# A change to a kernel

A Trainium2 kernel in raw Bass. Each change is traced through the code before it is run; then its result is given, and at the end why.

## The inputs

From the reference program:

~~~python
D_MODEL = 1024
BATCH = 1
SEQ = 128
DEPTH = 2
DEC_BATCH = 1
DEC_SEQ = 256
PAST_LEN = 128
GRID_W = 64
N_MIXERS = 2
N_HY = (DEPTH + 1) // 2
N_RG = DEPTH // 2
HY_ORDER = 2
HY_SHORT = 3
FILTER_BANDS = 16
FILTER_EMB = 1 + 2 * FILTER_BANDS
FILTER_HIDDEN = 64
FILTER_EPS = 1e-6
MIN_DECAY = math.log(1e-2) / 0.3
MAX_DECAY = math.log(1e-2) / 1.5
D_RNN = D_MODEL
RG_BLOCK = 256
RG_NBLOCKS = D_RNN // RG_BLOCK
RG_CONV = 4
RG_C = 8.0
N_EXPERTS = 16
N_GROUPS = 4
EXPERTS_PER_GROUP = N_EXPERTS // N_GROUPS
TOP_K = 2
D_EXPERT = 1024
MOE_BLOCK = 128
NORM_EPS = 1e-6
kernel_name = 'hybrid_hyena_rglru_moe_diffusion_step'
~~~

The reference program's inputs, by name, type and shape:

~~~text
x_prompt: float32 [1, 128, 1024]
x_sample: float32 [1, 256, 1024]
state_rglru: float32 [1, 1, 2, 1024]
c: float32 [1, 1024]
c_ctx: float32 [1024]
ada_w: float32 [2, 1024, 6144]
ada_b: float32 [2, 6144]
norm_mix: float32 [2, 1024]
norm_moe: float32 [2, 1024]
norm_final: float32 [1024]
hy_w_in: float32 [1, 1024, 3072]
hy_b_in: float32 [1, 3072]
hy_conv_w: float32 [1, 3, 3072]
hy_conv_b: float32 [1, 3072]
hy_f_w1: float32 [1, 33, 64]
hy_f_b1: float32 [1, 64]
hy_f_freq: float32 [1, 64]
hy_f_w2: float32 [1, 64, 64]
hy_f_b2: float32 [1, 64]
hy_f_w3: float32 [1, 64, 4096]
hy_f_skip: float32 [1, 2, 1024]
hy_w_out: float32 [1, 1024, 1024]
hy_b_out: float32 [1, 1024]
rg_w_in: float32 [1, 1024, 2048]
rg_b_in: float32 [1, 2048]
rg_conv_w: float32 [1, 4, 1024]
rg_conv_b: float32 [1, 1024]
rg_wa: float32 [1, 2, 4, 256, 256]
rg_ba: float32 [1, 2, 1024]
rg_wx: float32 [1, 2, 4, 256, 256]
rg_bx: float32 [1, 2, 1024]
rg_lambda: float32 [1, 2, 1024]
rg_w_out: float32 [1, 1024, 1024]
rg_b_out: float32 [1, 1024]
router_w: float32 [1024, 16]
router_bias: float32 [16]
moe_w1: float32 [2, 16, 1024, 1024]
moe_w3: float32 [2, 16, 1024, 1024]
moe_w2: float32 [2, 16, 1024, 1024]
~~~

## The kernel

This version passes the check below. Parts that the changes do not touch are left out, as marked.

~~~python
from contextlib import ExitStack
import collections
import math
import numpy as np
import concourse.bass as bass
from concourse import mybir
F32 = mybir.dt.float32
BF16 = mybir.dt.bfloat16
I32 = mybir.dt.int32
PE = mybir.EngineType.PE
ALU = mybir.AluOpType
ACT = mybir.ActivationFunctionType
AX = mybir.AxisListType.X
P = 128
D = 1024
KD = D // P
CTX, LAT, GRID = 128, 256, 64
N = CTX + LAT
NT = N // P
TILES = ((0,), (1, 2))
HALF = 512
# ... lines 22 to 29 left out
EXTRA = 32
# ... lines 31 to 41 left out
BA, BX, ST, NMIX, NMOE = 0, 16, 32, 48, 64
# ... lines 43 to 53 left out
def constants():
# ... lines 55 to 69 left out
    for name, n in (("lat", LAT), ("ctx", CTX)):
        k = np.arange(n) if n == CTX else np.concatenate([np.arange(0, n, 2), np.arange(n - 1, 0, -2)])
        sign = (-1.0) ** k
        at = np.pi * (2 * k[None, :] + 1) * (2 * np.arange(n)[:, None] + 1) / (4 * n)
        plus, minus = np.cos(at) + sign * np.sin(at), np.cos(at) - sign * np.sin(at)
# ... lines 75 to 80 left out
        at = np.pi * (2 * k[None, :] + 1) * filter_times(n)[:, None] / (2 * n)
        lag.insert(0, np.stack([np.cos(at), -sign * np.sin(at)], 1).reshape(n // P, P, 2 * P).transpose(1, 0, 2)
# ... lines 83 to 129 left out
PIECE = 2048
ADA = LAYERS * 24
X_AT, A_AT, FIRST_AT = (0, 1), (2, 3, 14), (2, 3, 14, 7, 8, 9, 0, 1)
# ... lines 133 to 144 left out
def plan():
# ... lines 146 to 149 left out
    for kind, n in stream():
        at = FIRST_AT[n] if kind == "ada" and n < 8 else A_AT[(n - 8) % 3] if kind == "ada" else \
            X_AT[n % 2] if kind == "in" else (A_AT + X_AT)[n]
        take((kind, n), f"piece{at}")
# ... lines 154 to 164 left out
def pool_plan():
# ... lines 166 to 181 left out
    for u, (engine, key) in enumerate(order):
# ... lines 183 to 186 left out
def program(nc, A, y_prompt, y_sample, new_state):
    where, (pool, pool_order, pool_count) = plan(), pool_plan()
    with ExitStack() as ctx:
# ... lines 190 to 192 left out
        def S(name):
            if name not in sems:
                sems[name] = ctx.enter_context(nc.semaphore(name))
            return sems[name]
# ... lines 197 to 202 left out
        misc = sb("misc", [P, KD * N])
# ... lines 204 to 211 left out
        VT = sb("VT", [P, 4, P])
# ... lines 213 to 216 left out
        PS = ctx.enter_context(nc.psum_tensor("PS", [P, 8, HALF], F32))
# ... lines 218 to 239 left out
        def tok3(at):
            return halves[:, at:at + NT * HALF].rearrange("p (t c) -> p t c", t=NT)
# ... lines 242 to 252 left out
        f_abs = [region[:, 0:T5].rearrange("p (t c) -> p t c", t=NT)
                 for region in (acc[:, :], h[:, :, :].rearrange("p t d -> p (t d)"))]
# ... lines 255 to 265 left out
        def cut(region, at, n):
            return region[:, at:at + n]
# ... lines 268 to 274 left out
        streams = ((0, slice(0, CTX)), (1, slice(CTX, N)))
# ... lines 276 to 278 left out
        Xpick = cut(misc, 1088, NT * EXTRA).rearrange("p (t r) -> p t r", t=NT)
        Xgpick = cut(misc, 1184, NT * P).rearrange("p (t r) -> p t r", t=NT)
        Xxg = cut(misc, 1568, 256)
        XxT = cut(misc, 1824, 256).rearrange("p (c m) -> p c m", m=P)
        XgpT = cut(misc, 2080, N)
        Xhid = cut(misc, 2464, 256)
        XhidT = cut(pre[:, :, :].rearrange("p a n -> p (a n)"), 0, 256).rearrange("p (c m) -> p c m", m=P)
        Xyo = cut(misc, 2720, 256)
        def gate_set(at):
            return [halves[:, at + 768 * i:at + 768 * i + 768].rearrange("p (c n) -> p c n", c=2) for i in range(4)]
# ... lines 289 to 296 left out
        def _(sp):
# ... lines 298 to 315 left out
            def k_piece(key, k):
                at = int(where[key][0][5:]) * PIECE
                return halves[:, at:at + PIECE].rearrange("p (k n) -> p k n", k=k)
# ... lines 319 to 338 left out
            for l in range(LAYERS):
                if l:
# ... lines 341 to 343 left out
                    for q, name in enumerate(("rg_wa", "rg_wx")):
# ... lines 345 to 406 left out
        def _(act):
# ... lines 408 to 417 left out
            def emptied(key, dst):
                u = pool[key][0]
                act.wait_ge(S("pl_mm"), u + 1)
                a.activation(dst, PS[:, 3 + u % 5, 0:dst.shape[1]], ACT.Copy).then_inc(S("pl_act"), 1)
# ... lines 422 to 427 left out
                act.wait_ge(S("f_red"), i + 1)
                a.activation(dst, f_arg[0:parts, :], ACT.Sin).then_inc(S("f_sin"), 1)
            def squares(tag, ks, sem=None, value=0):
                for n, k in enumerate(ks):
                    if sem is not None:
                        act.wait_ge(S(sem), value + n)
                    a.activation(h_ch[:, k, :], xc[:, k, :], ACT.Square).then_inc(S("sq"), 1)
            argument(0, 64)
            sine(0, 64, f_h1)
            argument(1, P)
            sine(1, P, stack[:, 0, :])
            act.wait_ge(S("f_sin"), 2)
            a.activation(stack[0:64, 1, :], stack[0:64, 0, :], ACT.Copy)
            a.activation(stack[64:P, 1, :], stack[64:P, 0, :], ACT.Copy, scale=-1.0).then_inc(S("f_stack"), 1)
            def norm_root(tag):
                act.wait_ge(S("ss_mm"), tag + 1)
                a.activation(rs, PS[:, NORM_BANK[tag], 0:96], ACT.Sqrt, bias=eps, scale=1.0 / D).then_inc(S("rms"), 1)
            def modulate(tag, ks):
                l = tag // 2
                sh = SH2 if tag % 2 else SH1
                act.wait_ge(S("modA"), tag + 1)
                for k in ks:
                    act.wait_ge(S("nrm"), before("nrm", tag) + k + 1)
                    for s, cs in streams:
                        ins = a.activation(hT3[:, k, cs], hT3[:, k, cs], ACT.Identity,
                                           bias=MOD[:, l, 8 * sh + k, s:s + 1], scale=MODA[:, tag, k, s:s + 1])
                    ins.then_inc(S("hT_act"), 1)
            def table(function):
                a.activation(small[:, 99:100], eps, function).then_inc(S("table"), 1)
            def norm(tag, sem, value):
                if tag:
                    table(ACT.Sqrt)
                squares(tag, NORM_ORDER[tag], sem, value)
                norm_root(tag)
                if tag % 2 == 0:
                    modulate(tag, range(BY_ACT))
            def expert_layer(l):
                with act.Fori(0, NE // UNROLL) as group:
                    for r in range(UNROLL):
                        e = group * UNROLL + r
                        extra = act.value_load(counts_i[0:1, bass.ds(e, 1)], min_val=0, max_val=NX)
                        done = act.value_load(counts_i[0:1, NE:][0:1, bass.ds(e, 1)], min_val=0, max_val=2 * LAYERS * NX)
                        act.wait_ge(S("w1_mm"), before("w1_mm", l) + e + 1)
                        a.activation(hid, PS[:, 2, :], ACT.Sigmoid).then_inc(S("sig"), 1)
# ... lines 472 to 487 stand in the diff
                        if r:
                            with act.If(group < NE // UNROLL - 1):
                                for i, bank in enumerate(TOKEN_BANKS):
                                    act.wait_ge(S("xT_mm"), before("xT_mm", l) + 2 * group + i + 3)
                                    a.activation(xT[:, i, :, :], PS[:, bank, :].rearrange("p (c m) -> p c m", m=P), ACT.Copy) \
                                        .then_inc(S("xT"), 1)
                        if r:
                            act.wait_ge(S("gpT_mm"), before("gpT_mm", l) + group + 1)
                            act.wait_ge(S("c_mm"), SPREAD + before("c_mm", l) + 8 * group)
                            a.activation(gpT, PS[:, 3, 0:N], ACT.Copy).then_inc(S("gpT"), 1)
                        act.wait_ge(S("w2_mm"), before("w2_mm", l) + e + 1)
                        act.wait_ge(S("c_mm"), SPREAD + before("c_mm", l) + 8 * group)
                        a.activation(yo[1][BASE * r:BASE * r + BASE, :], PS[BASE:2 * BASE, 6, :], ACT.Copy) \
                            .then_inc(S("yo_act"), 1)
            def spectrum(i):
                for ft in (0, 2):
                    for r in range(2):
                        emptied(("K", i, ft, r), spec[i][r][:, ft, :])
            def filter_abs(i):
                act.wait_ge(S("pl_dve"), pool["rows", i, NT - 1, 1][2])
                if i:
                    act.wait_ge(S("pl_mm"), pool["sums", i - 1][0] + 1)
                a.activation(fab, fb, ACT.Abs).then_inc(S("f_abs"), 1)
                a.activation(f_abs[i // 2], fa, ACT.Abs).then_inc(S("f_abs"), 1)
            def ada_rows(g):
                act.wait_ge(S("ada_mm"), 8 * g + 8)
                if g:
                    act.wait_ge(S("pl_mm"), pool["mod", g - 1][0] + 1)
                a.activation(RG, PS[:, 2, :], ACT.Copy).then_inc(S("rows_ev"), 1)
            def in_tile(ct):
                act.wait_ge(S("in_mm0"), ct + 1)
                if ct >= 2:
                    act.wait_ge(S("cv_done0"), ct - 1)
                a.activation(pre[:, ct % 2, :], PS[:, ct % 2, 0:N], ACT.Identity,
                             bias=VT[:, 0, HB + ct:HB + ct + 1]).then_inc(S("in_ev0"), 1)
                act.wait_ge(S("in_ev0"), ct + 1)
                dst = (acc_ch, h_ch, misc3)[ct // 8][:, ct % 8, :]
                a.activation(dst, pre[:, ct % 2, :], ACT.Identity, bias=VT[:, 0, HCB + ct:HCB + ct + 1],
                             scale=VT[:, 0, HW + 24 + ct:HW + 25 + ct]).then_inc(S("cv_mid0"), 1)
            def skip(i):
                n, hh = i // 2, i % 2
                act.wait_ge(S("pl_mm"), pool["z", i, NT - 1][0] + 1)
                for b in range(4):
                    ct = 4 * hh + b
                    a.activation(zf[hh][:, b, :], zf[hh][:, b, :], ACT.Copy,
# ... lines 533 to 646 left out
            for l in range(LAYERS):
# ... lines 648 to 653 left out
                def token_tile(n):
                    i = TOKEN_ORDER[n]
                    act.wait_ge(S("tok_mm"), before("tok_mm", l) + n + 1)
                    a.activation(h[:, i // 2, i % 2 * HALF:i % 2 * HALF + HALF].rearrange("p (k c) -> p k c", k=4),
                                 PS[:, 2 + i, :].rearrange("p (c k) -> p k c", k=4), ACT.Copy).then_inc(S("tok"), 1)
                act.wait_ge(S("bias_mm"), l + 1)
                a.activation(bias_col, PS[:, 4, 0:2], ACT.Copy).then_inc(S("bias_ev"), 1)
                act.wait_ge(S("raw_mm"), l + 1)
                a.activation(pre[:, 0, :], PS[:, 5, 0:N], ACT.Copy).then_inc(S("raw_ev"), 1)
# ... lines 663 to 669 left out
                for i, bank in enumerate(TOKEN_BANKS):
                    act.wait_ge(S("xT_mm"), before("xT_mm", l) + i + 1)
                    a.activation(xT[:, i, :, :], PS[:, bank, :].rearrange("p (c m) -> p c m", m=P), ACT.Copy) \
# ... lines 673 to 693 left out
        def _(pe):
            def mm(out, lhsT, rhs, start, stop):
                return nc.tensor.matmul(out, lhsT, rhs, start=start, stop=stop)
            def tr(out, in_):
                n = in_.shape[0]
                return nc.tensor.transpose(out, in_, ident[0:n, 0:n])
# ... lines 700 to 702 left out
            def piece(key):
                sem, use = where[key]
                pe.wait_ge(S(sem), 16 * use)
                at = int(sem[5:]) * PIECE
                return halves[:, at:at + PIECE]
            def ada(*pieces):
                for n in pieces:
# ... lines 710 to 712 left out
                    for j in range(4):
                        last = mm(PS[32 * j:32 * j + 32, 2, :], cT[:, k, :], w[:, HALF * j:HALF * j + HALF],
# ... lines 715 to 722 left out
            def mod_columns(g):
                bank = take(("mod", g))
                pe.wait_ge(S("rows_ev"), g + 1)
                for c in range(4):
                    last = tr(PS[:, bank, P * c:P * c + P], RG[:, P * c:P * c + P])
                last.then_inc(S("pl_mm"), 1)
            def filter_rows(i):
                n, hh = i // 2, i % 2
                for t in range(NT):
                    for s in range(2):
                        bank = take(("rows", i, t, s))
                        mm(PS[:, bank, :], stack[:, s, P * t:P * t + P], w3[:, n, HALF * hh:HALF * hh + HALF],
                           True, True).then_inc(S("pl_mm"), 1)
            def spectrum(i):
                lat = lags[:, 2 * CTX:].rearrange("p (k r f) -> p k r f", k=2, r=2)
                pe.wait_ge(S("pl_dve"), pool["rows", i, NT - 1, 1][2])
                for r, src in enumerate((fa, fb)):
                    bank = take(("K", i, 0, r))
                    mm(PS[:, bank, :], lags[:, CTX * r:CTX * r + CTX], src[:, 0, :], True, True).then_inc(S("pl_mm"), 1)
                for r, src in enumerate((fa, fb)):
                    for k in (1, 0):
                        bank = take(("K", i, 1 + k, r))
                        mm(PS[:, bank, :], lat[:, k, r, :], src[:, 1 + k, :], True, True).then_inc(S("pl_mm"), 1)
            def filter_sums(i):
                pe.wait_ge(S("f_rows"), i + 1)
                bank = take(("sums", i))
                for b in range(4):
                    cs = slice(P * b, P * b + P)
                    mm(PS[:, bank, 64 * b:64 * b + 32], fab[:, 0, cs], ones[:, 0:32], True, True)
                    mm(PS[:, bank, 64 * b + 32:64 * b + 64], fab[:, 1, cs], ones[:, 0:32], True, False)
                    last = mm(PS[:, bank, 64 * b + 32:64 * b + 64], fab[:, 2, cs], ones[:, 0:32], False, True)
                last.then_inc(S("pl_mm"), 1)
            def z_rows(i):
                pe.wait_ge(S("fold"), i + 1)
                for t in range(NT):
                    bank = take(("z", i, t))
                    for b in range(4):
                        last = tr(PS[:, bank, P * b:P * b + P], zf[i % 2][:, b, P * t:P * t + P])
                    last.then_inc(S("pl_mm"), 1)
            def transform(i, *fts):
                lat = const("fwd_lat").rearrange("p (r f) -> p r f", r=2)
                pe.wait_ge(S("pl_act"), pool["z", i, NT - 1][2])
                for ft in fts:
                    for r in range(2):
                        bank = take(("Z", i, ft, r))
                        if ft == 0:
                            ins = mm(PS[:, bank, :], const("fwd_ctx")[64 * r:64 * r + 64, :],
                                     z_tok[64 * r:64 * r + 64, 0, :], True, True)
                        else:
                            ins = mm(PS[:, bank, :], lat[:, r, P * (ft - 1):P * ft], z_tok[:, 1 + r, :], True, True)
                        ins.then_inc(S("pl_mm"), 1)
            def inverse(i):
# ... lines 775 to 777 left out
                for b in range(4):
                    bank = take(("y", i, b))
                    cs = slice(P * b, P * b + P)
                    for r in range(2):
                        mm(PS[:, bank, 64 * r:64 * r + 64], spec[i][r][:, 0, cs], ctx_[:, r, :], True, True)
                        for k in range(2):
                            last = mm(PS[:, bank, CTX + P * r:CTX + P * r + P], spec[i][r][:, 1 + k, cs],
                                      lat[:, 2 * r + k, :], k == 0, k == 1)
                    last.then_inc(S("pl_mm"), 1)
            def spin(n, source=None, bank=0):
                rows = VT[:, :, :].rearrange("p a b -> p (a b)") if source is None else source
                for _ in range(n):
                    mm(PS[:, bank, :], ident if source is None else source[:, 0:P], rows, True, True)
# ... lines 791 to 793 left out
            mm(PS[0:64, 1, 0:N], f_w1, features, True, True).then_inc(S("f_mm"), 1)
            def norm_sums(tag):
                for n, k in enumerate(NORM_ORDER[tag]):
                    pe.wait_ge(S("sq"), before("sq", tag) + n + 1)
                    for q in range(4):
                        last = mm(PS[32 * q:32 * q + 32, NORM_BANK[tag], 0:96], ones[:, 0:32],
                                  h_ch[:, k, 96 * q:96 * q + 96], n == 0, n == KD - 1)
                last.then_inc(S("ss_mm"), 1)
            def norm_spread(tag):
                pe.wait_ge(S("rinv"), tag + 1)
                for q in range(4):
                    last = mm(PS[:, 1, 96 * q:96 * q + 96], ident[:, 32 * q:32 * q + 1].broadcast_to([P, P]), rs,
# ... lines 806 to 824 left out
            def in_tile(ct):
# ... lines 826 to 828 left out
                for k in range(KD):
                    last = mm(PS[:, ct % 2, 0:N], w[:, k, P * (ct % 2):P * (ct % 2) + P], hT3[:, k, :],
                              k == 0, k == KD - 1)
                last.then_inc(S("in_mm0"), 1)
            def out_half(half, dcs):
                for q in (2 * half, 2 * half + 1):
                    piece(("out", q))
                for dc in dcs:
                    for k in range(4 * half, 4 * half + 4):
                        w = piece(("out", k // 2)).rearrange("p (k n) -> p k n", k=2)
                        last = mm(PS[:, dc, 0:N], w[:, k % 2, P * dc:P * dc + P], acc_ch[:, k, :], k == 0, k == KD - 1)
                    if half:
                        last.then_inc(S("o_mm"), 1)
            def mixer0():
                spin(4, RG)
                pe.wait_ge(S("f_sin"), 1)
                mm(PS[:, 1, 0:N], f_w2, f_h1, True, True).then_inc(S("f_mm"), 1)
# ... lines 846 to 896 left out
            def mixer1():
                def in_tile1(i):
# ... lines 899 to 904 left out
                    for k in range(KD):
                        if i == 0:
                            channel_ready(2, k)
                        last = mm(PS[:, ct % 2, 0:N], w[:, k, P * (ct % 4):P * (ct % 4) + P], hT3[:, k, :],
                                  k == 0, k == KD - 1)
                    last.then_inc(S("in_mm1"), 1)
                def gates(j):
# ... lines 912 to 914 left out
                    for m, key in enumerate(("wa", "wx")):
# ... lines 916 to 918 left out
                        for c in range(2):
# ... lines 920 to 922 left out
                            for k in range(2):
                                last = mm(PS[:, 2 + u % 6, 0:N], w[:, 8 * d + 2 * n + k, P * c:P * c + P],
                                          h_ch[:, 2 * n + k, :], k == 0, k == 1)
                            last.then_inc(S("rg_mm"), 1)
                def out_tiles(dcs, ks):
                    for dc in dcs:
                        for k in ks:
                            w = wslot(("out", 1, k // 4)).rearrange("p (k n) -> p k n", k=4)
                            last = mm(PS[:, out_bank(1, dc), 0:N], w[:, k % 4, P * dc:P * dc + P], acc_ch[:, k, :],
# ... lines 932 to 948 left out
                tr(PS[0:16, 0, 0:P], state_cols).then_inc(S("st_mm"), 1)
# ... lines 950 to 954 left out
            def token_tile(l, i):
                t, half = i // 2, i % 2
                for c in range(4):
                    last = tr(PS[:, 2 + i, P * c:P * c + P], hT3[:, 4 * half + c, P * t:P * t + P])
                last.then_inc(S("tok_mm"), 1)
            def router_raw(l):
                pe.wait_ge(S("rw_mod"), l + 1)
                for kk in range(2):
                    for j in range(4):
                        last = mm(PS[32 * j:32 * j + 32, 4, 0:2], rw[:, j + 4 * kk, :], MOD[:, l, 8 * SH2 + j + 4 * kk, :],
                                  kk == 0, kk == 1)
                last.then_inc(S("bias_mm"), 1)
                for s, cs in streams:
                    for kk in range(2):
                        for j in range(4):
                            last = mm(PS[32 * j:32 * j + 32, 5, cs], rw_mod[:, s, j + 4 * kk, :], xc[:, j + 4 * kk, cs],
                                      kk == 0, kk == 1)
                last.then_inc(S("raw_mm"), 1)
            def router(l):
                pe.wait_ge(S("bias_ev"), l + 1)
                pe.wait_ge(S("rt_ev"), before("rt_ev", l) + 1)
                for t in range(NT):
                    s = 0 if t == 0 else 1
                    out = PS[:, 6, NE * t:NE * t + NE]
                    mm(out, bias_col[:, s:s + 1].broadcast_to([P, P]), const("fold"), True, False)
                    last = mm(out, pre[:, 0, P * t:P * t + P], const("fold"), False, True)
                last.then_inc(S("rt_mm"), 1)
                if l == 0:
                    pe.wait_ge(S("v_in"), 16)
                spin(2)
                for n, i in enumerate(TOKEN_ORDER):
                    if n in (0, 3):
                        pe.wait_ge(S("hT_act"), turned_act(2 * l + 1) + 4 * (i % 2) + 4)
                    if 2 + i == 6:
                        pe.wait_ge(S("rt_max"), before("rt_max", l) + 1)
                    token_tile(l, i)
                spin(1)
                pe.wait_ge(S("rt_mask"), before("rt_mask", l) + 1)
                mask = e3(chosen[:, 0:3 * NE])
                mm(PS[:, 1, 0:4 * NE], earlier_rows, chosen, True, False)
                for u in range(NT):
                    out = PS[:, 1, NE * (u + 1):NE * (NT + 1)].rearrange("p (t e) -> p t e", e=NE)
                    last = mm(out, all_rows, mask[:, u:u + 1, :].broadcast_to([P, NT - u, NE]), False, u == NT - 1)
                last.then_inc(S("rt_mm"), 1)
                spin(1)
# ... lines 1000 to 1011 stand in the diff
                    at = HALF * i + P * c
                    for t in range(NT):
                        last = mm(PS[:, TOKEN_BANKS[i], P * c:P * c + P], h[:, t, at:at + P], pick[:, t, :],
                                  t == 0, t == NT - 1)
                last.then_inc(S("xT_mm"), 1)
            def weight(r, c):
                return ring[:, moe_slot(r, c), :].rearrange("p (k n) -> p k n", k=4)
            def expert_layer(l):
                def arrived(c, r, group):
                    slot = moe_slot(r, c)
                    use = where["moe", l, slot][1]
                    if c < 4:
                        pe.wait_ge(S(f"w_ready{slot}"), 16 * use + group * 16)
                    else:
                        pe.wait_ge(S(f"w_ready{slot}"), 16 * (use + r) + group * 32)
                def extra_pass(r, group, e, n):
                    m, width = EXTRA, 256
# ... lines 1029 to 1065 stand in the diff
                for i in range(2):
                    tokens_of_two(i)
                pe.wait_ge(S("route"), before("route", l) + 1)
                m = BASE
                def combine(k, bank):
                    g, c = k // 4, k % 4
                    mm(PS[:, bank, 0:N], yo[g][:, P * c:P * c + P], gpT, True, True).then_inc(S("c_mm"), 1)
                def passed(passes_done, bank):
                    at = [b for k, b in X_COMBINE].index(bank)
                    pe.wait_ge(S("x_acc"), X_ADDED - 8 + 8 * passes_done + at + 1)
                def spread(l, pair, passes_done, lo, hi):
                    for i in range(lo, hi):
                        bank = SPREAD_BANKS[i]
                        if i == 0:
                            pe.wait_ge(S("acc_done"), added(l, pair))
                        if bank in SPREAD_BANKS[:i]:
                            pe.wait_ge(S("acc_done"), added(l, pair, SPREAD_BANKS.index(bank) + 1))
                        else:
                            passed(passes_done, bank)
                        combine(COMBINE[i][0], bank)
                with nc.Fori(0, NE // UNROLL, engines=[PE], head_slot={PE: 0}) as group:
                    for r in range(UNROLL):
                        e = group * UNROLL + r
                        extra = pe.value_load(counts_i[0:1, bass.ds(e, 1)], min_val=0, max_val=NX)
                        done = pe.value_load(counts_i[0:1, NE:][0:1, bass.ds(e, 1)], min_val=0, max_val=2 * LAYERS * NX)
                        for b, at, half_sem, done_sem in ((2, 0, "w1_first", "w1_mm"), (3, 2, "w13_first", "w13_mm")):
                            for k in range(KD):
                                half = k // 4
                                c = at + half
                                if k % 4 == 0:
                                    if b == 2 and r == 0:
                                        pe.wait_ge(S("xT"), before("xT", l) + 2 * group + half + 1)
                                    arrived(c, r, group)
                                for g in range(2):
                                    last = mm(PS[m * g:m * g + m, b, :], xT[:, half, k % 4, m * r:m * r + m],
                                              weight(r, c)[:, k % 4, HALF * g:HALF * g + HALF], k == 0, k == KD - 1)
                                if k == 3:
                                    last.then_inc(S(half_sem), 1)
                            last.then_inc(S(done_sem), 1)
                        pe.wait_ge(S("yo"), GATED + before("yo", l) + e)
                        pe.wait_ge(S("yo_act"), GATED + before("yo_act", l) + e)
                        with pe.If(extra > 0):
                            with pe.Fori(0, extra) as j:
                                extra_pass(r, group, e, done + j)
# ... lines 1110 to 1119 left out
                        for c in range(4):
                            last = tr(PS[:, 2, P * c:P * c + P], chunk(hid, c))
# ... lines 1122 to 1124 left out
                        if r:
# ... lines 1126 to 1130 left out
                            for t in range(NT):
                                last = tr(PS[:, 3, P * t:P * t + P], gpick[:, t, :])
# ... lines 1133 to 1139 left out
                        for k in range(KD):
# ... lines 1141 to 1143 left out
                            for g in range(2):
                                last = mm(PS[m * g:m * g + m, 6, :], hidT[:, k % 4, m * half:m * half + m],
                                          weight(r, 4 + half)[:, k % 4, HALF * g:HALF * g + HALF], k == 0, k == KD - 1)
# ... lines 1147 to 1168 left out
            for i, (half, t) in enumerate(Y_ORDER):
                pe.wait_ge(S("acc_done"), added(LAYERS, 0) + 4 + 4 * half)
                bank = 2 + 2 * t + half
                for c in range(4):
                    last = tr(PS[:, bank, P * c:P * c + P], xc[:, 4 * half + c, P * t:P * t + P])
                last.then_inc(S("y_mm"), 1)
        @block.vector
        def _(dve):
# ... lines 1177 to 1208 left out
            def norm_scale(tag):
                l = tag // 2
                sc_, at = ((SC1, NMIX), (SC2, NMOE))[tag % 2]
                weight = VT[:, 2, at + 8 * l:at + 8 * l + 8].unsqueeze(2).broadcast_to([P, KD, 2])
                v.scalar_tensor_tensor(MODA[:, tag, :, :], MOD[:, l, 8 * sc_:8 * sc_ + 8, :], 1.0, weight,
# ... lines 1214 to 1256 left out
            def tap(dst, src, weight, shift, rows):
                for lo, n, w in ((0, CTX, CTX), (CTX, LAT, rows)):
# ... lines 1259 to 1264 left out
                    last = v.scalar_tensor_tensor(o, i, weight, o, ALU.mult, ALU.add)
# ... lines 1266 to 1273 left out
            def filter_rows(i):
                cs = slice(HALF * (i % 2), HALF * (i % 2) + HALF)
# ... lines 1276 to 1279 left out
                for t in range(NT):
                    for s, dst in enumerate((fa, fb)):
# ... lines 1282 to 1340 left out
            def gate(i):
                c4 = slice(4 * (i % 2), 4 * (i % 2) + 4)
# ... lines 1343 to 1444 left out
            def recurrence(j):
                d, n = j % 2, j // 2
                R, I, E, Q = sets[j % 3]
                two = slice(2 * n, 2 * n + 2)
# ... lines 1449 to 1456 left out
                for c in range(2):
                    col = ST + 8 * d + 2 * n + c
                    for s, lo, hi in ((0, 0, CTX), (1, CTX, N)):
                        at = (lambda ap: ap[:, lo:hi]) if d == 0 else (lambda ap: ap[:, lo:hi][:, ::-1])
                        last = v.tensor_tensor_scan(at(out[:, c, :]), at(R[:, c, :]), at(Q[:, c, :]),
# ... lines 1462 to 1476 left out
            def mixed(n):
                two = slice(2 * n, 2 * n + 2)
# ... lines 1479 to 1601 left out
            def count_extras(l):
                over = misc[0:1, 2048:2048 + NE * NX].rearrange("p (e m) -> p e m", m=NX)
                extra_f, total_f = misc[0:1, 2240:2256], misc[0:1, 2256:2272]
                count = misc[0:1, 2272:2288]
                link(v.tensor_copy(count, PS[0:1, 1, NT * NE:(NT + 1) * NE]))
                link(v.tensor_tensor(over, count.unsqueeze(2).broadcast_to([1, NE, NX]),
                                     const("limits")[0:1, :].unsqueeze(1).broadcast_to([1, NE, NX]), ALU.is_gt))
                link(v.tensor_reduce(extra_f, over, AX, ALU.add))
                link(v.tensor_tensor_scan(total_f, const("ones")[0:1, 0:NE], extra_f, passes, ALU.mult, ALU.add))
                link(v.tensor_copy(passes, total_f[:, NE - 1:NE]))
                link(v.tensor_tensor(total_f, total_f, extra_f, ALU.subtract))
                link(v.tensor_copy(counts_i[:, 0:NE], extra_f))
                link(v.tensor_copy(counts_i[:, NE:2 * NE], total_f))
                if l == 0:
                    v.memset(small[0:1, 97:98], 0.0).then_inc(S("x_acc"), X_ADDED)
                v.memset(small[0:1, 95:96], 0.0).then_inc(S("route"), 1)
                dve.wait_ge(S("route"), before("route", l) + 1)
            def expert_layer(l):
                base_iota = const("iota_base")
                extra_iota = const("iota_extra")
                def take(dst, src, e):
                    return v.tensor_copy(dst, src[:, :, bass.ds(e, 1)].rearrange("p t o -> p (t o)"))
                def one_hot(dst, iota, rank, gate, m, sem):
                    for t in range(NT):
                        if gate is None:
                            last = v.tensor_scalar(dst[:, t, :], iota, rank[:, t:t + 1], None, ALU.is_equal)
                        else:
                            times = dst.shape[2] // m
                            to = dst[:, t, :].rearrange("p (g m) -> p g m", g=times)
                            last = v.tensor_scalar(to, iota.unsqueeze(1).broadcast_to([P, times, m]), rank[:, t:t + 1],
                                                   gate[:, t:t + 1], ALU.is_equal, ALU.mult)
                    return last.then_inc(S(sem), 1)
                def add_expert(l, k, bank):
                    for s, cs in streams:
                        ins = v.scalar_tensor_tensor(xc[:, k, cs], PS[:, bank, cs], MOD[:, l, 8 * G2 + k, s:s + 1],
                                                     xc[:, k, cs], ALU.mult, ALU.add)
                    return ins
                def add_output(l, pair, tiles, passes_done=None):
                    dve.wait_ge(S("acc_done"), added(l, pair))
                    if passes_done is not None:
                        dve.wait_ge(S("x_acc"), X_ADDED + 8 * passes_done)
                    for i, (k, bank) in enumerate(tiles):
                        dve.wait_ge(S("c_mm"), before("c_mm", l) + 8 * pair + i + 1)
                        add_expert(l, k, bank).then_inc(S("acc_done"), 1)
                def extra_picks():
                    one_hot(Xpick, extra_iota, xcols[:, 0:3], None, EXTRA, "x_pickA")
# ... lines 1648 to 1665 stand in the diff
                        dve.wait_ge(S("x_c_mm"), 8 * n + i + 1)
                        add_expert(l, k, bank).then_inc(S("x_acc"), 1)
                    assert xch.n == DVE_EXTRA_LINKS
                for r in range(UNROLL):
                    v.tensor_tensor(pick[:, :, BASE * r:BASE * r + BASE],
                                    base_iota.unsqueeze(1).broadcast_to([P, NT, BASE]),
                                    rankm[:, :, r:r + 1].broadcast_to([P, NT, BASE]), ALU.is_equal).then_inc(S("pick"), 1)
                count_extras(l)
                gate_weights()
                with dve.Fori(0, NE // UNROLL) as group:
                    for r in range(UNROLL):
                        e = group * UNROLL + r
                        ch = Chain(dve, S("moe_chain"), DVE_BASE_LINKS * (e + NE * l))
                        extra = dve.value_load(counts_i[0:1, bass.ds(e, 1)], min_val=0, max_val=NX)
                        done = dve.value_load(counts_i[0:1, NE:][0:1, bass.ds(e, 1)], min_val=0, max_val=2 * LAYERS * NX)
                        take(xcols[:, 0:3], rankm, e)
                        take(xcols[:, 3:6], gates, e)
                        take(cols[:, 0:3], rankm, e)
                        take(cols[:, 3:6], gates, e)
                        ch.link(take(pcols, rankm, e + 2))
                        ch.link(v.tensor_scalar(xcols[:, 0:3], xcols[:, 0:3], -float(BASE), None, ALU.add))
                        extra_picks()
                        dve.wait_ge(S("xT_mm"), before("xT_mm", l) + 2 * group + 2)
                        one_hot(pick[:, :, BASE * r:BASE * r + BASE], base_iota, pcols, None, BASE, "pick")
                        dve.wait_ge(S("sig"), before("sig", l) + e + 1)
                        ch.link(v.tensor_tensor(hid, hid, PS[:, 2, :], ALU.mult))
                        one_hot(gpick[:, :, BASE * r:BASE * r + BASE], base_iota, cols[:, 0:3], cols[:, 3:6], BASE,
                                "gpick")
                        dve.wait_ge(S("w13_mm"), before("w13_mm", l) + e + 1)
                        v.tensor_tensor(hid, hid, PS[:, 3, :], ALU.mult).then_inc(S("hid"), 1)
                        with dve.If(extra > 0):
                            with dve.Fori(0, extra) as j:
                                extra_pass(group, r, e, done + j)
                        if not r:
                            with dve.If(group > 0):
                                add_output(l, group, [(k, bank) for (k, _), bank in zip(COMBINE, SPREAD_BANKS)], done + extra)
                        dve.wait_ge(S("x_pick"), done + extra + e + (NE * l + 1))
                        dve.wait_ge(S("gpick"), before("gpick", l) + e + 1)
                        dve.wait_ge(S("w2_mm"), before("w2_mm", l) + e + 1)
                        dve.wait_ge(S("c_mm"), SPREAD + before("c_mm", l) + 8 * group)
                        v.tensor_copy(yo[0][BASE * r:BASE * r + BASE, :], PS[0:BASE, 6, :]).then_inc(S("yo"), 1)
                        assert ch.n == DVE_BASE_LINKS, ch.n
                add_output(l, NE // UNROLL, last_tiles(l))
            for l in range(LAYERS):
                if l == 0:
                    mixer0()
                else:
                    norm(2 * l)
                    mixer1()
                residual(l)
                route(l)
                expert_layer(l)
            dve.wait_ge(S("y_sq"), 6)
            two = sumsq.rearrange("p (t h) -> p t h", h=2)
            link(v.tensor_tensor(rstd, two[:, :, 0], two[:, :, 1], ALU.add))
            v.tensor_scalar(rstd, rstd, 1.0 / D, EPS, ALU.mult, ALU.add).then_inc(S("y_var"), 1)
            dve.wait_ge(S("y_rms"), 1)
            link(v.reciprocal(rstd, rstd))
            dve.wait_ge(S("nf_in"), 16)
            for t in range(NT):
                v.scalar_tensor_tensor(h[:, t, :], PS[:, 2 + 2 * t:4 + 2 * t, :].rearrange("p b n -> p (b n)"),
                                       rstd[:, t:t + 1], nf, ALU.mult, ALU.mult).then_inc(S("y_out"), 1)
Z_ORDER = ((0, 0), (0, 1), (1, 0), (2, 0), (1, 1), (2, 1))
COMBINE = ((0, 2), (4, 3), (1, 4), (5, 5), (2, 7), (6, 0), (3, 6), (7, 1))
Y_ORDER = ((0, 0), (0, 1), (0, 2), (1, 0), (1, 1), (1, 2))
# ... lines 1731 to 1736 stand in the diff
_OUTS = [(1, CTX, D), (1, LAT, D), (1, 1, 2, D)]
def laid_out(inputs, features):
    vectors = np.zeros((4, P, P), np.float32)
    def put(block, at, a):
        rows = np.asarray(a, np.float32).reshape(-1, P)
        vectors[block, at:at + rows.shape[0]] = rows
    for block, at, name in ((0, HB, "hy_b_in"), (0, HW, "hy_conv_w"), (0, HCB, "hy_conv_b"), (1, SKIP, "hy_f_skip"),
                            (1, RB, "rg_b_in"), (1, RW, "rg_conv_w"), (1, RCB, "rg_conv_b"), (1, LAM, "rg_lambda"),
                            (2, BA, "rg_ba"), (2, BX, "rg_bx"), (2, ST, "state_rglru"), (2, NMIX, "norm_mix"),
                            (2, NMOE, "norm_moe"), (3, ADAB, "ada_b"), (3, BO, "hy_b_out"), (3, BO + 8, "rg_b_out"),
                            (1, COND, "c_ctx"), (1, COND + 8, "c")):
        put(block, at, inputs[name])
    for i, name in enumerate(("hy_f_b1", "hy_f_freq", "hy_f_b2")):
        vectors[0, FCOL + i] = np.tile(np.asarray(inputs[name]).reshape(-1), 2)
    vectors[2, RBIAS:RBIAS + NE] = np.asarray(inputs["router_bias"]).reshape(NE, 1)
    x = np.concatenate([np.asarray(inputs["x_prompt"])[0], np.asarray(inputs["x_sample"])[0]], 0)
    router = np.zeros((P, KD, 32), np.float32)
    router[:, :, 0:NE] = np.asarray(inputs["router_w"]).reshape(KD, P, NE).transpose(1, 0, 2)
    filter_in = np.zeros((64, 576), np.float32)
    filter_in[0:33, 0:N] = features
    filter_in[0:33, N:N + 64] = np.asarray(inputs["hy_f_w1"])[0]
    filter_in[:, N + 64:N + 192] = np.tile(np.asarray(inputs["hy_f_w2"])[0], (1, 2))
    return np.ascontiguousarray(vectors.transpose(2, 0, 1)), \
        np.ascontiguousarray(x.T.reshape(KD, P, N).transpose(1, 0, 2)), router, filter_in
def kernel(**inputs):
    import concourse.bacc as bacc
    from concourse.bass_utils import run_bass_kernel_spmd
    nc = bacc.Bacc("TRN2", target_bir_lowering=False, num_devices=1, dynamic_dma_scratch_size=1024)
    arrays = {name: np.ascontiguousarray(inputs[name]) for name in _INS}
    arrays["cst"], features, arrays["window"], arrays["lag"] = constants()
    arrays["vectors"], arrays["x"], arrays["router_cols"], arrays["filter_in"] = laid_out(inputs, features)
    A = {name: nc.dram_tensor(f"in_{name}", a.shape, F32, kind="ExternalInput").ap() for name, a in arrays.items()}
    outs = [nc.dram_tensor(f"out_{i}", shape, F32, kind="ExternalOutput").ap() for i, shape in enumerate(_OUTS)]
    program(nc, A, *outs)
    r = run_bass_kernel_spmd(nc, [{f"in_{n}": a for n, a in arrays.items()}], core_ids=[0])
    return tuple(r.results[0][f"out_{i}"] for i in range(len(_OUTS)))
~~~

## The check

Each version is built for the chip and then run in the instruction-level simulator with its race detector on. The run must end, and the outputs must be finite and agree with the reference within bounds. A version can fail by a data race, a semaphore race, a deadlock, NaN or inf, wrong values, a read of memory that it has not written, or a refusal by the build. The simulator fills memory that was never written with NaN and refuses most reads of bytes that still belong to an earlier tile.

## Change 1, to the kernel above

~~~diff
--- before.py
+++ after.py
@@ -472,16 +472,16 @@
                         with act.If(extra > 0):
                             with act.Fori(0, extra) as j:
                                 n = done + j
-                                act.wait_ge(S("x_xT_mm"), n + 1)
-                                a.activation(XxT, PS[:, 1, 0:256].rearrange("p (c m) -> p c m", m=P), ACT.Copy) \
-                                    .then_inc(S("x_xT"), 1)
+                                for c in range(2):
+                                    act.wait_ge(S("x_xT_mm"), n * 2 + (c + 1))
+                                    a.activation(XxT[:, c, :], PS[:, X_T_BANKS[c], 0:P], ACT.Copy).then_inc(S("x_xT"), 1)
                                 act.wait_ge(S("x_w1_mm"), X_BEGUN + n + 1)
                                 a.activation(Xhid, PS[:, 4, 0:256], ACT.Sigmoid).then_inc(S("x_sig"), 1)
                                 act.wait_ge(S("x_gpT_mm"), n + 1)
                                 a.activation(XgpT, PS[:, 7, 0:N], ACT.Copy).then_inc(S("x_gpT"), 1)
-                                act.wait_ge(S("x_hT_mm"), n + 1)
-                                a.activation(XhidT, PS[:, 0, 0:256].rearrange("p (c m) -> p c m", m=P), ACT.Copy) \
-                                    .then_inc(S("x_hT"), 1)
+                                for c in range(2):
+                                    act.wait_ge(S("x_hT_mm"), n * 2 + (c + 1))
+                                    a.activation(XhidT[:, c, :], PS[:, X_T_BANKS[c], 0:P], ACT.Copy).then_inc(S("x_hT"), 1)
                         act.wait_ge(S("hidT_mm"), before("hidT_mm", l) + e + 1)
                         a.activation(hidT, PS[:, 2, :].rearrange("p (c m) -> p c m", m=P), ACT.Copy) \
                             .then_inc(S("hidT"), 1)
@@ -1000,12 +1000,12 @@
                 pe.wait_ge(S("tok"), before("tok", l + 1))
             def chunk(rows, c):
                 return rows[:, 2 * P * (c // 2):2 * P * (c // 2) + 2 * P].rearrange("p (c j) -> p j c", j=2)[:, c % 2, :]
-            def gather(l, bank, groups, picked, width):
+            def gather(l, bank, groups, picked, width, c):
                 m = P // groups
                 for t in range(NT):
                     for g in range(groups):
-                        last = mm(PS[m * g:m * g + m, bank, 0:width], picked[:, t, :],
-                                  h[:, t, width * g:width * g + width], t == 0, t == NT - 1)
+                        at = width * g + P * c
+                        last = mm(PS[m * g:m * g + m, bank, 0:P], picked[:, t, :], h[:, t, at:at + P], t == 0, t == NT - 1)
                 return last
             def tokens_of_two(i):
                 for c in range(4):
@@ -1029,37 +1029,39 @@
                     pe.wait_ge(S("x_pick"), n + e + (NE * l + 1))
                     pe.wait_ge(S("acc_done"), added(l, group, 8 * r))
                     pe.wait_ge(S("x_acc"), X_ADDED + 8 * n)
-                    gather(l, 0, 4, Xpick, width).then_inc(S("x_G_mm"), 1)
-                    pe.wait_ge(S("x_xg"), n + 1)
                     for c in range(2):
-                        last = tr(PS[:, 1, P * c:P * c + P], Xxg[:, P * c:P * c + P])
-                    last.then_inc(S("x_xT_mm"), 1)
-                    pe.wait_ge(S("x_xT"), n + 1)
+                        gather(l, X_G_BANKS[c], 4, Xpick, width, c).then_inc(S("x_G_mm"), 1)
+                    for c in range(2):
+                        pe.wait_ge(S("x_xg"), n * 2 + (c + 1))
+                        tr(PS[:, X_T_BANKS[c], 0:P], Xxg[:, P * c:P * c + P]).then_inc(S("x_xT_mm"), 1)
                     for b, at, done_sem in ((4, 0, "x_w1_mm"), (5, 2, "x_w13_mm")):
-                        for k in range(KD):
+                        for i, k in enumerate(X_ORDER):
+                            if b == 4 and i % 4 == 0:
+                                pe.wait_ge(S("x_xT"), n * 2 + (k % 2 + 1))
                             for g in range(4):
                                 last = mm(PS[m * g:m * g + m, b, 0:width], XxT[:, k % 2, m * (k // 2):m * (k // 2) + m],
-                                          weight(r, at + k // 4)[:, k % 4, width * g:width * g + width], k == 0, k == KD - 1)
+                                          weight(r, at + k // 4)[:, k % 4, width * g:width * g + width], i == 0, i == KD - 1)
                         last.then_inc(S(done_sem), 1)
                     for t in range(NT):
                         last = tr(PS[:, 7, P * t:P * t + P], Xgpick[:, t, :])
                     last.then_inc(S("x_gpT_mm"), 1)
-                    pe.wait_ge(S("x_hid"), n + 1)
                     for c in range(2):
-                        last = tr(PS[:, 0, P * c:P * c + P], chunk(Xhid, c))
-                    last.then_inc(S("x_hT_mm"), 1)
-                    pe.wait_ge(S("x_hT"), n + 1)
-                    for k in range(KD):
+                        pe.wait_ge(S("x_hid"), n * 2 + (c + 1))
+                        tr(PS[:, X_T_BANKS[c], 0:P], chunk(Xhid, c)).then_inc(S("x_hT_mm"), 1)
+                    for i, k in enumerate(X_ORDER):
+                        if i % 4 == 0:
+                            pe.wait_ge(S("x_hT"), n * 2 + (k % 2 + 1))
                         arrived(4 + k // 4, r, group)
                         for g in range(4):
                             last = mm(PS[m * g:m * g + m, 6, 0:width], XhidT[:, k % 2, m * (k // 2):m * (k // 2) + m],
-                                      weight(r, 4 + k // 4)[:, k % 4, width * g:width * g + width], k == 0, k == KD - 1)
+                                      weight(r, 4 + k // 4)[:, k % 4, width * g:width * g + width], i == 0, i == KD - 1)
                     last.then_inc(S("x_w2_mm"), 1)
-                    pe.wait_ge(S("x_yo"), n + 1)
                     pe.wait_ge(S("x_gpT"), n + 1)
                     pe.wait_ge(S("hid"), before("hid", l) + e + 1)
-                    for k, bank in X_COMBINE:
+                    for i, (k, bank) in enumerate(X_COMBINE):
                         g, kk = k // 2, k % 2
+                        if i % 4 == 0:
+                            pe.wait_ge(S("x_yo"), n * 2 + (kk + 1))
                         mm(PS[:, bank, 0:N], Xyo[m * g:m * g + m, P * kk:P * kk + P], XgpT[m * g:m * g + m, :],
                            True, True).then_inc(S("x_c_mm"), 1)
                 pe.wait_ge(S("pick"), before("pick", l) + UNROLL)
@@ -1648,18 +1650,22 @@
                     one_hot(Xgpick, extra_iota, xcols[:, 0:3], xcols[:, 3:6], EXTRA, "x_pick")
                 def extra_pass(group, r, e, n):
                     xch = Chain(dve, S("x_chain"), DVE_EXTRA_LINKS * n)
-                    dve.wait_ge(S("x_G_mm"), n + 1)
-                    v.tensor_copy(Xxg, PS[:, 0, 0:256]).then_inc(S("x_xg"), 1)
+                    for c in range(2):
+                        dve.wait_ge(S("x_G_mm"), n * 2 + (c + 1))
+                        v.tensor_copy(Xxg[:, P * c:P * c + P], PS[:, X_G_BANKS[c], 0:P]).then_inc(S("x_xg"), 1)
                     dve.wait_ge(S("x_sig"), n + 1)
                     xch.link(v.tensor_tensor(Xhid, Xhid, PS[:, 4, 0:256], ALU.mult))
                     dve.wait_ge(S("x_w13_mm"), X_BEGUN + n + 1)
-                    v.tensor_tensor(Xhid, Xhid, PS[:, 5, 0:256], ALU.mult).then_inc(S("x_hid"), 1)
+                    for c in range(2):
+                        at = slice(P * c, P * c + P)
+                        v.tensor_tensor(Xhid[:, at], Xhid[:, at], PS[:, 5, at], ALU.mult).then_inc(S("x_hid"), 1)
                     dve.wait_ge(S("x_pick"), n + e + (NE * l + 1))
                     dve.wait_ge(S("x_gpT_mm"), n + 1)
                     xch.link(v.tensor_scalar(xcols[:, 0:3], xcols[:, 0:3], -float(EXTRA), None, ALU.add))
                     extra_picks()
                     dve.wait_ge(S("x_w2_mm"), n + 1)
-                    v.tensor_copy(Xyo, PS[:, 6, 0:256]).then_inc(S("x_yo"), 1)
+                    for c in range(2):
+                        v.tensor_copy(Xyo[:, P * c:P * c + P], PS[:, 6, P * c:P * c + P]).then_inc(S("x_yo"), 1)
                     dve.wait_ge(S("acc_done"), added(l, group, 8 * r))
                     dve.wait_ge(S("x_acc"), X_ADDED + 8 * n)
                     for i, (k, bank) in enumerate(X_COMBINE):
@@ -1731,6 +1737,8 @@
 SPREAD_BANKS = (6, 4, 5, 7, 1, 0, 3, 4)
 TOKEN_BANKS = (0, 5)
 TOKEN_ORDER = (0, 2, 4, 1, 3, 5)
+X_ORDER = (0, 2, 4, 6, 1, 3, 5, 7)
+X_G_BANKS, X_T_BANKS = (0, 5), (1, 0)
 X_COMBINE = ((0, 0), (2, 2), (4, 6), (6, 4), (1, 5), (3, 7), (5, 3), (7, 1))
 _INS = ["ada_w", "norm_final", "hy_w_in", "hy_f_w3", "hy_w_out", "rg_w_in", "rg_wa", "rg_wx", "rg_w_out", "moe_w1",
         "moe_w3", "moe_w2"]
~~~

### Trace

1. Hunks in order.
- ACT extra pass: XxT and XhidT are copied in two halves, from `PS[:, X_T_BANKS[c], 0:P]` (banks 1, 0). `x_xT` and `x_hT` now rise by 2 per pass.
- `gather`: gains `c`, writes 128 columns of one bank instead of 256.
- PE extra pass: gathers go to banks 0 and 5, transposes to banks 1 and 0; the w1/w13/w2 loops follow X_ORDER; waits on `x_xg`, `x_xT`, `x_hid`, `x_hT`, `x_yo` are split by half.
- DVE extra pass: Xxg, the second Xhid product and Xyo are made in halves, each half with its own increment.
- Constants X_ORDER, X_G_BANKS, X_T_BANKS.

2. Semaphore counts.
- Per pass, `x_G_mm`, `x_xg`, `x_xT_mm`, `x_xT`, `x_hid`, `x_hT_mm`, `x_hT` and `x_yo` each get 2 increments. Waits ask for 2n+1 and 2n+2: pass 0 gives 1, 2; pass 5 gives 11, 12. These match.
- `x_w1_mm`, `x_w13_mm`, `x_gpT_mm`, `x_w2_mm`, `x_sig` still rise once and keep n+1 (with X_BEGUN where it stood).
- The chain still has two links, the sig product and the xcols subtraction, so `assert xch.n == DVE_EXTRA_LINKS` keeps its count.

3. Gather. With width 256, g=3, c=1, `at` = 896, ending at 1024 = D, in bounds. Each quadrant (m=32) of one bank holds one group of three matmuls, start at t=0. The two c use different banks, so no open group is cleared.
- Is bank 5 free for the new early gather? The waits on `acc_done` and `x_acc` stand before it, and DVE's last bank 5 read in the previous pass is the combine add that raises `x_acc`.
- The ACT reads of TOKEN_BANKS (0, 5) are covered by the base pass: at r=0 its `xT` wait with half=1 precedes this pass on PE. At r=1 the `acc_done` target includes 8 adds, so the spread banks are consumed. Where the next tokens are gathered is left out, but ACT's copies for them stand after the extra pass of r=1. No fault appears from the printed lines.

4. Transposes of Xxg. `tr(PS[:, X_T_BANKS[c], 0:P], Xxg[:, P * c:P * c + P])` reads contiguous half c, and DVE wrote `Xxg[:, P * c:P * c + P]` before increment c+1.
- c=0 writes bank 1. c=1 writes bank 0, whose gather half DVE had finished reading at `x_xg` 2n+1.
- Bank 5 is rewritten by w13 only after `x_xg` 2n+2 was met. Closed.

5. w1/w13. X_ORDER puts k=0,2,4,6 first, needing XxT[:,0,:] (2n+1), then k=1,3,5,7, with the wait at i=4 for 2n+2. Start is at i=0, stop at i=7. Column chunk k equals 2·(k//2)+k%2, which agrees with the gather layout. Bank 4 and bank 5 sums are complete before DVE multiplies. Closed.

6. Xhid halves. DVE: `at = slice(P * c, P * c + P)`, then `v.tensor_tensor(Xhid[:, at], Xhid[:, at], PS[:, 5, at], ALU.mult).then_inc(S("x_hid"), 1)`. Increment 2n+1 means columns 0..127 are final; 2n+2 means 128..255 are.
- PE: `pe.wait_ge(S("x_hid"), n * 2 + (c + 1))`, then `tr(PS[:, X_T_BANKS[c], 0:P], chunk(Xhid, c))`.
- Does chunk 0 lie inside columns 0..127? `chunk` is `rows[:, 2 * P * (c // 2):2 * P * (c // 2) + 2 * P].rearrange("p (c j) -> p j c", j=2)[:, c % 2, :]`. For c=0 the slice is 0..255; in "(c j)" j is the fast index with size 2. Chunk 0 is therefore columns 0, 2, ..., 254 and chunk 1 is 1, 3, ..., 255.
- So at pass 0, after `x_hid` reaches 1, PE reads columns 128, 130, ..., 254 while DVE's second product, whose increment brings `x_hid` to 2, may still be writing 128..255.
- Is there another wait on PE that orders it? Between w13 and the c=0 transpose PE has only the gpT transposes and the `x_hid` wait. The second product itself waits for nothing further from PE. The Trainium skill's overview page says engines are independent processors and synchronize only through semaphores. Nothing orders this pair: a read against a write of the same SBUF bytes.

7. XhidT and w2. ACT copies bank 1 then bank 0 after `x_hT_mm` 2n+1, 2n+2. PE rewrites banks 1 and 0 only after the `x_xT` waits. The w2 loop waits `x_hT` at i=0 and i=4, and `arrived` is called for chunks 4 and 5 in both sweeps, which only repeats met waits. Apart from step 6, the order holds.

8. Xyo halves and the combine. DVE copies `PS[:, 6, P * c:P * c + P]` twice, `x_yo` 2n+1 then 2n+2. PE waits 2n+1 at i=0 and 2n+2 at i=4.
- Entries 0..3 of X_COMBINE are (0,0), (2,2), (4,6), (6,4), all kk=0, so the Xyo half they read is ready.
- Entry 2 writes `PS[:, 6, 0:N]`, columns 0..383 of bank 6, under only `x_yo` 2n+1. DVE's second copy reads bank 6 columns 128..255, and its completion is 2n+2.
- Nothing orders that read with the matmul's write. The skill's PSUM page also makes a TensorE write and a VectorE read of one bank and quadrant at once a collision. A second unordered pair.
- Entries 4..7 wait for 2n+2. Bank 0 was read last by ACT's hT copy (2n+2, waited), and bank 4's readers finished before `x_hid`. Bank 7's reader ended before `x_gpT`.

9. Deadlock and build. PE needs DVE's Xxg, DVE needs PE's gathers, ACT needs the transposes: the order is acyclic. Operands stay on the usual engines, with 128-column PSUM slices inside a bank. No operand appears that the rules refuse.

10. Weighing. Both faults need an extra pass to run (`extra > 0`), that is an expert with more tokens than BASE. The counts depend on the data and are not printed, but 384 tokens × top 2 over 16 experts average 48. BASE is 64 (`m * g` with g in 0..1 filling 128 partitions), so some expert above 64 is plausible. On any such pass the Xhid transpose is met first, with no ordering on any schedule; the bank 6 write follows. Wrong values could come of the same overlap, but the race detector would meet it first. The forecast is a data race.

Verdict before the run: it fails with a data race (chance of passing: 4 in 100).

### Result

The version failed with a data race.

~~~text
RaceCondition: Single-core race (core 0)
READ(misc) without proper synchronization with prior op WRITE(misc) which is DVE instruction #457, but this READ is only synchronized with DVE instructions through #456.
Prior Instruction I-5940 : DVE TensorTensor out=[dt.float32@misc_set+2592:[[3072, 128], [1, 128]]] in=[dt.float32@misc_set+2592:[[3072, 128], [1, 128]], dt.float32@PS_set+2688:[[4096, 128], [1, 128]]] op=AluOpType.mult  update:S[x_hid]++1
Current Instruction I-3227 :  PE Matmult wait:S[x_hid]>=R[PE_tmp_3149] out=[dt.float32@PS_set+512:[[4096, 128], [1, 128]]] in=[dt.float32@cst_set:[[426, 128], [1, 128]], dt.float32@misc_set+2464:[[3072, 128], [2, 128]]] start_tensor_calc=True stop_tensor_calc=True is_transpose=True tile_size=(128, 128) tile_position=(0, 0)  update:S[x_hT_mm]++1
~~~

## Trying a fix

Step 6 found it: DVE #457, writing at misc+2592, is the second `x_hid` product; the PE read at misc+2464, step 2, is chunk 0, ordered only through #456. The products must split by column parity, as `chunk` does. Step 8's bank 6 pair is mended too.

~~~diff
--- before.py
+++ after.py
@@ -1061,6 +1061,6 @@
                     for i, (k, bank) in enumerate(X_COMBINE):
                         g, kk = k // 2, k % 2
-                        if i % 4 == 0:
-                            pe.wait_ge(S("x_yo"), n * 2 + (kk + 1))
+                        if i in (0, 2):
+                            pe.wait_ge(S("x_yo"), n * 2 + (i // 2 + 1))
                         mm(PS[:, bank, 0:N], Xyo[m * g:m * g + m, P * kk:P * kk + P], XgpT[m * g:m * g + m, :],
                            True, True).then_inc(S("x_c_mm"), 1)
@@ -1658,6 +1658,7 @@
                     dve.wait_ge(S("x_w13_mm"), X_BEGUN + n + 1)
                     for c in range(2):
-                        at = slice(P * c, P * c + P)
-                        v.tensor_tensor(Xhid[:, at], Xhid[:, at], PS[:, 5, at], ALU.mult).then_inc(S("x_hid"), 1)
+                        part = Xhid.rearrange("p (c j) -> p j c", j=2)[:, c, :]
+                        up = PS[:, 5, 0:256].rearrange("p (c j) -> p j c", j=2)[:, c, :]
+                        v.tensor_tensor(part, part, up, ALU.mult).then_inc(S("x_hid"), 1)
                     dve.wait_ge(S("x_pick"), n + e + (NE * l + 1))
                     dve.wait_ge(S("x_gpT_mm"), n + 1)
~~~

Each product now writes exactly the columns that its transpose reads, and the second Xyo copy is counted before a matmul writes bank 6. Semaphore totals and the two chain links stay unchanged. The remaining risk is a checker that treats interleaved columns as one range and reports the odd write against the even read, or a fault resting on left-out lines. Passing is the likelier outcome. Chance of passing: 80 in 100.

The patched version passed the check.

The run bears out step 6: with the products split by column parity, the check reports no race. The patch cures the fault and keeps the split. The split by parity is not the only cure: a wait for 2n+2 on `x_hid` before the first transpose would order the read too, but would give up the overlap of that transpose with the second product. No run tested the `x_yo` hunk alone, so the bank 6 race rests on reading; that hunk gives up overlap, since the combine matmuls of entries 2 and 3 now wait for the second `Xyo` copy. The patched version was not run on a chip.

## Why change 1 failed

A count on `x_hid` vouches for the columns written before it, so the count that a transpose waits for must cover every column that it reads. The earlier kernel had the same strided `chunk` read, but a single 256-column product raised `x_hid` before either transpose.

A chip would be exposed too: by the Trainium skill's architecture overview, engines run in parallel and synchronize only through semaphores. Whether the timing would lose there is not run.

The trace in hindsight. The forecast of a data race was right. Step 6 decided it, by expanding `chunk` and finding the columns of chunk 0 from 128 to 254 covered only by the second increment.

Step 8's second pair, the matmul into bank 6 after `x_yo` 2n+1 while DVE's second copy still reads that bank, was not reported by the failing run. The patched version waits for 2n+2 before that matmul, so the passing run does not show whether the check would have refused it.

Step 10 inferred that `extra > 0` occurs, from an average of 48 and a BASE of 64; the reported instructions belong to the extra pass, so one ran. Step 3 left open where the next tokens are gathered, on left-out lines; the patched version keeps the bank 5 gather and passes.

To carry over. When one semaphore increment is split into per-half increments, expand the consumer's access pattern and check that everything it reads after a wait was written before the increment which that wait asks for; a strided reader can reach into both of two contiguous halves. Check also that a bank being copied out in halves is not overwritten after only the first.
